# A change to a kernel

A Trainium2 kernel in Tile. Each change is traced through the code before it is run; then its result is given, and at the end why.

## The inputs

From the reference program:

~~~python
D_MODEL = 1024
BATCH = 1
SEQ = 256
DEPTH = 2
GRID_W = 64
CTX_LEN = 256
HEAD_DIM = 64
N_BRANCH = 4
BRANCH_W = 512
Q_BLOCK = 128
ROPE_BASE = 10000.0
EPS = 1e-6
NEG = -1e30
WIN_HEADS = 8
WIN_KV_HEADS = 2
WIN_RADIUS = 128
WIN_BLOCK = 128
DIF_HEADS = 4
DIF_QK_DIM = 64
DIF_V_DIM = 128
NAT_HEADS = 8
NAT_WIN_ROWS = 8
NAT_WIN_COLS = 16
MLA_HEADS = 8
MLA_NOPE = 64
MLA_ROPE = 32
MLA_V = 64
MLA_Q_LORA = 256
MLA_KV_LORA = 128
N_EXPERTS = 16
N_GROUPS = 4
TOP_K = 2
D_EXPERT = 512
MOE_BLOCK = 256
IN_SIZES = (WIN_HEADS * HEAD_DIM, WIN_KV_HEADS * HEAD_DIM, WIN_KV_HEADS * HEAD_DIM,
            DIF_HEADS * 2 * DIF_QK_DIM, DIF_HEADS * 2 * DIF_QK_DIM, DIF_HEADS * DIF_V_DIM,
            NAT_HEADS * HEAD_DIM, NAT_HEADS * HEAD_DIM, NAT_HEADS * HEAD_DIM,
            MLA_Q_LORA, MLA_KV_LORA + MLA_ROPE, N_BRANCH * D_MODEL)
D_IN = sum(IN_SIZES)
kernel_name = 'hybrid_gated_mixers_grouped_moe_diffusion_block'
~~~

The reference program's inputs, by name, type and shape:

~~~text
x: float32 [1, 256, 1024]
c: float32 [1, 1024]
ctx: float32 [1, 256, 1024]
c_ctx: float32 [1024]
ada_w: float32 [2, 1024, 6144]
ada_b: float32 [2, 6144]
norm1_g: float32 [2, 1024]
norm2_g: float32 [2, 1024]
w_in: float32 [2, 1024, 8352]
win_q_norm: float32 [2, 64]
win_k_norm: float32 [2, 64]
win_sink: float32 [2, 8]
dif_q_norm: float32 [2, 64]
dif_k_norm: float32 [2, 64]
dif_lambda: float32 [2, 4, 64]
dif_subln: float32 [2, 128]
nat_q_norm: float32 [2, 64]
nat_k_norm: float32 [2, 64]
nat_rpb: float32 [2, 8, 15, 31]
mla_q_a_norm: float32 [2, 256]
mla_wq_b: float32 [2, 256, 768]
mla_kv_a_norm: float32 [2, 128]
mla_wkv_b: float32 [2, 128, 1024]
mla_q_norm: float32 [2, 96]
mla_k_norm: float32 [2, 96]
w_branch: float32 [2, 4, 512, 1024]
w_out: float32 [2, 1024, 1024]
router_w: float32 [1024, 16]
router_b: float32 [16]
moe_w1: float32 [2, 16, 1024, 512]
moe_w3: float32 [2, 16, 1024, 512]
moe_w2: float32 [2, 16, 512, 1024]
~~~

## The kernel

This version passes the check below. Parts that the changes do not touch are left out, as marked.

~~~python
import math
from contextlib import ExitStack
import numpy as np
import concourse.bass as bass
import concourse.tile as tile
from concourse import mybir
from concourse._compat import with_exitstack
F32 = mybir.dt.float32
F32R = mybir.dt.float32r
BF16 = mybir.dt.bfloat16
I32 = mybir.dt.int32
AF = mybir.ActivationFunctionType
OP = mybir.AluOpType
AX = mybir.AxisListType
PSUM = bass.MemoryType.PSUM
DRAM = bass.MemoryType.DRAM
P = 128
D = 1024
KT = D // P
L = 2
NE = 16
F = 512
EPS = 1e-6
# ... lines 24 to 29 left out
SM = [("wqn", 64), ("wkn", 64), ("dqn", 64), ("dkn", 64), ("nqn", 64), ("nkn", 64),
      ("mqn", 96), ("mkn", 96), ("mqa", 256), ("mkva", 128), ("sub", 128),
      ("sink", 8), ("rb", 16)]
SMO = {}
_o = 0
for _n, _w in SM:
    SMO[_n] = (_o, _w)
    _o += _w
NSM = _o
CS = [("ident", 128), ("natm", 64), ("cos", 64), ("sin", 64), ("cosm", 32), ("sinm", 32),
      ("iota", 128), ("encg", 4), ("pidx", 1), ("cv", 32)]
CSO = {}
_o = 0
for _n, _w in CS:
    CSO[_n] = (_o, _w)
    _o += _w
NCS = _o
def shape_constants():
    c = np.zeros((P, NCS), np.float32)
    def put(name, v):
        o, w = CSO[name]
        c[:, o:o + w] = v
    p = np.arange(P)[:, None]
    j = np.arange(P)[None, :]
    put("ident", (p == j))
    col = np.arange(P) % 64
    st = np.clip(col - 8, 0, 48)[:, None]
    cc = np.arange(64)[None, :]
    put("natm", np.where((cc >= st) & (cc < st + 16), 0.0, NEG))
    for dim, cn, sn in ((64, "cos", "sin"), (32, "cosm", "sinm")):
        t = np.arange(256)
        q = dim // 4
        inv = np.exp(np.float32(-math.log(10000.0)) * np.arange(q, dtype=np.float32) / np.float32(q)).astype(np.float32)
        rows = (t // 64).astype(np.float32)[:, None]
        cols = (t % 64).astype(np.float32)[:, None]
        ang = np.concatenate([rows * inv, cols * inv], 1).astype(np.float32)
        h = dim // 2
        put(cn, np.cos(ang).reshape(2, P, h).transpose(1, 0, 2).reshape(P, 2 * h))
        put(sn, np.sin(ang).reshape(2, P, h).transpose(1, 0, 2).reshape(P, 2 * h))
    put("iota", j)
    put("encg", 4.0 - np.arange(4)[None, :])
    put("pidx", p)
    t, k = np.arange(4)[None, None, :], np.arange(2)[None, :, None]
    cv = np.zeros((P, 2, 4, 4), np.float32)
    cv[..., 0], cv[..., 1] = 128.0 * (t + 4 * k) - NOROW, np.arange(P)[:, None, None]
    cv[..., 2], cv[..., 3] = 128.0 * t - NOROW, 128.0 * (t + 2 * k) - NOROW
    put("cv", cv.reshape(P, 32))
    return c
class Stream:
    def __init__(self, nc, pool, tag, cap, width, hl=None):
        self.nc, self.pool, self.tag, self.cap, self.width = nc, pool, tag, cap, width
        self.pieces, self.sub = [], []
        self.nd = self.ns = self.live = 0
        self.hlb = hl
        self.lim = self.slim = 1 << 30
        self.spare = []
    def add(self, loads, kts, w, split=True):
        i = len(self.pieces)
        self.pieces.append(dict(loads=loads, kts=kts, w=w, raw=None, hl={}, left=kts, s0=len(self.sub)))
        if split:
            g = max(1, min(kts, 512 // w))
            self.pieces[i]["g"] = g
            for k in range(0, kts, g):
                self.sub.append((i, k))
        return i
    def issue(self):
        while self.nd < min(len(self.pieces), self.lim) and (self.live < self.cap or self.spare):
# ... lines 97 to 100 left out
            if pc["own"]:
                tiles = [self.pool.tile([P, self.width], F32, name="raw", tag=self.tag, bufs=BUFS[self.tag])]
# ... lines 103 to 105 left out
            pc["raw"] = tiles
# ... lines 107 to 115 left out
    def _split(self, upto):
        while self.ns <= min(upto, len(self.sub) - 1):
            i, k = self.sub[self.ns]
# ... lines 119 to 122 left out
            if pc["raw"] is None:
                return
            w, g = pc["w"], pc["g"]
            n = self.width // len(pc["raw"])
            raw = pc["raw"][k * w // n][:, k * w % n:k * w % n + g * w]
            hi = self.pool.tile([P, 512], F32R, name="whi", tag="whi", bufs=BUFS["whi"])
            lo = self.pool.tile([P, 512], F32R, name="wlo", tag="wlo", bufs=BUFS["whi"])
            self.hlb(hi[:, :g * w], lo[:, :g * w], raw, self.ns)
            for q in range(g):
                pc["hl"][k + q] = (hi[:, q * w:(q + 1) * w], lo[:, q * w:(q + 1) * w])
# ... lines 133 to 135 left out
            self.ns += 1
    def hl(self, i, k, ahead=True):
        pc = self.pieces[i]
        s = pc["s0"] + k // pc["g"]
        self._split(s)
        if ahead:
            self._split(s + BUFS["whi"] - 1)
        self.issue()
        return pc["hl"][k]
    def raw(self, i):
        self.issue()
# ... lines 147 to 153 stand in the diff
BUFS = {"whi": 4, "b8": 7, "t4": 10, "t2": 12, "qp": 8, "yh": 2}
@with_exitstack
def kernel_body(ctx: ExitStack, tc: tile.TileContext, a, out, dbg=None, depth=L):
    nc = tc.nc
    dbg = dbg or {}
    ctx.enter_context(tc.manual_schedule(engines={mybir.EngineType.SP}))
    gp = ctx.enter_context(tc.tile_pool(name="gp", bufs=1))
    psp = ctx.enter_context(tc.tile_pool(name="psp", bufs=1, space=PSUM))
    dr = ctx.enter_context(tc.tile_pool(name="dr", bufs=1, space=DRAM))
    mm = nc.tensor.matmul
    tp = nc.tensor.transpose
    act = nc.scalar.activation
    V = nc.vector
    G = nc.gpsimd
# ... lines 168 to 170 left out
    def acc(name="acc"):
        return psp.tile([P, 512], F32, name=name, tag="acc", bufs=4)
    def psS(i):
        return psp.tile([P, 512], F32, name=f"S{i}", tag=f"S{i}", bufs=1)
    def psT():
        return psp.tile([P, 512], F32, name="T", tag="T", bufs=2)
    def b8(name="b8"):
        return gp.tile([P, 2048], F32, name=name, tag="b8", bufs=BUFS["b8"])
    def b8r(name):
        return gp.tile([P, 2048], F32R, name=name, tag="b8", bufs=BUFS["b8"])
    def t4(name="t4"):
        return gp.tile([P, 1024], F32, name=name, tag="t4", bufs=BUFS["t4"])
    def t2(name="t2"):
        return gp.tile([P, 512], F32, name=name, tag="t2", bufs=BUFS["t2"])
    def t2r(name):
        return gp.tile([P, 512], F32R, name=name, tag="t2", bufs=BUFS["t2"])
    def small(n=8):
        return gp.tile([P, n], F32, name="sml", tag=f"sml{n}", bufs=16)
    def r2(lo):
        t = "yl" if lo else "yh"
        return gp.tile([P, 512], F32R, name=t, tag=t, bufs=BUFS["yh"])
    def pmul(o, i, s, s2=1.0):
        G.tensor_scalar(o, i, s, s2, op0=OP.mult, op1=OP.mult)
    QX = V.tensor_copy
    ev = [0]
    def evac(o, i):
        ev[0] += 1
        if ev[0] % 2:
            act(o, i, AF.Copy)
        else:
            V.tensor_copy(o, i)
    def parts(hi, lo, src):
        act(hi, src, AF.Copy)
        V.tensor_tensor(lo, src, hi, op=OP.subtract)
    def transposes(src, kts):
        pt = psT()
        for k, kt in enumerate(kts):
            tp(pt[:, k * P:(k + 1) * P], src[:, kt * P:(kt + 1) * P], ident)
        return pt
    def mm3(o, s, whl, start, stop):
        mm(o, s[0], whl[0], start=start, stop=False)
        mm(o, s[0], whl[1], start=False, stop=False)
        mm(o, s[1], whl[0], start=False, stop=stop)
    cst = gp.tile([P, NCS], F32, name="cst")
    nc.sync.dma_start(cst, a["consts"])
    def C(name):
        o, w = CSO[name]
        return cst[:, o:o + w]
    ident = C("ident")
# ... lines 220 to 230 left out
    wm = Stream(nc, gp, "b8", 0, 2048, moe_parts)
    modd = [dr.tile([2, 6 * D], F32, name=f"mod{l}") for l in range(L)]
    xd = dr.tile([512, D], F32, name="xd")
    NT = [4 if l < depth - 1 else 2 for l in range(depth)]
    h2d = [dr.tile([NT[l] * P, D], F32, name=f"h2d{l}") for l in range(depth)]
    fd = [dr.tile([2 * NT[l] * P, D], F32, name=f"fd{l}") for l in range(depth)]
    lsw = [dr.tile([NE, P], F32, name=f"lsw{l}") for l in range(depth)]
    lst = [dr.tile([2 * NE, P], I32, name=f"lst{l}") for l in range(depth)]
    AB = [[gp.tile([P, 2, KT], F32, name=f"A{l}"), gp.tile([P, 2, KT], F32, name=f"B{l}")] for l in range(L)]
    AB2 = [[gp.tile([P, 2, KT], F32, name=f"A2{l}"), gp.tile([P, 2, KT], F32, name=f"B2{l}")] for l in range(L)]
    ada_ids, IDS, E_IDS = {}, [dict() for _ in range(L)], {}
# ... lines 242 to 266 left out
    def plan_branch(l, n, j):
        ids = IDS[l].setdefault(("b", n, j), [])
        wb = a["w_branch"][l][n]
        cs = slice(j * 512, j * 512 + 512)
# ... lines 271 to 289 left out
    def plan_expert(l, e, which):
# ... lines 291 to 296 left out
        else:
            for k0 in range(0, 4, 2):
                raw = a["moe_w2"][l][e][k0 * P:(k0 + 2) * P, :].rearrange("(k p) n -> p k n", p=P)
# ... lines 300 to 379 left out
    def ada_round(l, r, final=None, bank=None, nxt=None):
        st = {}
        def step(kt):
# ... lines 383 to 389 left out
            raw = wa.raw(ada_ids[l, r][kt])
# ... lines 391 to 411 left out
        pt = psT()
# ... lines 413 to 415 left out
    def ada0(c):
        pm = psT()
        for h in range(2):
            raw = wa.raw(2 * c + h)
# ... lines 420 to 427 left out
        pt = transposes(ms, range(4))
# ... lines 429 to 434 left out
        A_, B_ = AB[0]
# ... lines 436 to 455 left out
    nhalf = gp.tile([P, 16], F32, name="nhalf")
    V.memset(nhalf, -0.5)
    def rstd_of(ss, n, scale):
        r = small()[:, :n]
        G.tensor_scalar(r, ss, scale, EPS, op0=OP.mult, op1=OP.add)
        G.tensor_tensor(r, r, nhalf[:, :n], op=OP.pow)
        return r
# ... lines 463 to 510 left out
    def attention_layer(l, T, hT):
        ctxq = l < depth - 1
        QT = list(range(4 if ctxq else 2))
# ... lines 514 to 531 left out
        def norm_heads(x, H, hd, ct, stt, rot0):
# ... lines 533 to 535 left out
            ss = small()
# ... lines 537 to 564 left out
        def qk_post(nats, tiles, H, gname, dst, lo=None):
# ... lines 566 to 652 left out
        def dif_slots(operands, Vt, yT):
# ... lines 654 to 669 left out
            def pv(h, t):
# ... lines 671 to 676 left out
                ss = small()
# ... lines 678 to 723 left out
                    w["V"] = gp.tile([P, 512], F32, name="wV", tag="wV").rearrange("p (t n) -> p t n", t=4)
# ... lines 725 to 727 left out
                V.tensor_copy(w["V"][:, t, :], ps[:, P:2 * P])
# ... lines 729 to 749 left out
        def stage_qkv(pre, gq, gk, br):
# ... lines 751 to 782 left out
            def bias(pi, t):
# ... lines 784 to 791 left out
        def stage_mla():
# ... lines 793 to 804 left out
            def p1(t):
                n = nats["ma", t]
                sq = t2("sq")
                ss = small()
# ... lines 809 to 847 left out
                    V.tensor_copy(w["V"][:, t, hf * 256:(hf + 1) * 256].rearrange("p (h d) -> p h d", h=4), pv[:, :, 64:128])
# ... lines 849 to 863 left out
            def slots(hf):
                def ops(pi, tok, ks):
                    h0 = 2 * pi % 4
                    r = []
                    for i in range(2):
                        q, k = Q[hf][0:96, h0 + i, tok], [v[0:96, h0 + i, ks] for v in K[hf]]
                        hi, lo = (qp()[0:96] for _ in range(2))
# ... lines 871 to 916 left out
    for t in range(4):
        xt = t4("xt")
# ... lines 919 to 928 left out
    for t in range(4):
        xn = t4("xn")
        ss = small()
        act(xn, xts[t], AF.Square, accum_out=ss[:, 0:1])
        r = rstd_of(ss[:, 0:1], 1, 1.0 / D)
        V.tensor_scalar(xn, xts[t], r, None, op0=OP.mult)
        for half in range(2):
# ... lines 936 to 939 left out
    def h0(kt):
        hf = t2("hf")
        x_ = xnT[kt // 4][:, kt % 4]
        A_, B_ = AB[0]
# ... lines 944 to 973 left out
    rw = gp.tile([P, KT, NE], F32, name="rw")
    tri_b = gp.tile([P, P], BF16, name="tri_b")
    iota = C("iota")
    V.tensor_scalar(tri_b, iota, C("pidx"), None, op0=OP.is_gt)
    winm = gp.tile([P, 2, P], BF16, name="winm")
    V.tensor_scalar(winm[:, 0], iota, C("pidx"), NEG, op0=OP.is_gt, op1=OP.mult)
    V.tensor_scalar(winm[:, 1], iota, C("pidx"), NEG, op0=OP.is_lt, op1=OP.mult)
    ones_b = gp.tile([P, P], BF16, name="ones_b")
    V.memset(ones_b, 1.0)
    for l in range(depth):
        last = l == depth - 1
        nT = NT[l]
        QT = list(range(nT))
        ns = 1 if last else 2
# ... lines 988 to 1024 left out
        else:
            z = t4("z")
            G.memset(z, 0.0)
# ... lines 1028 to 1033 left out
        if last:
# ... lines 1035 to 1049 left out
        if last:
# ... lines 1051 to 1055 left out
        wm.lim = E_IDS[l, NE - 1, 2][-1][-1][0] + 1
        wm.cap = 5
        wm.issue()
        if not last:
# ... lines 1060 to 1065 left out
        for half in range(2):
            for t in QT:
                pt = transposes(mt[t], range(half * 4, half * 4 + 4))
                o = [hT[i][:, half * 4:half * 4 + 4, t * P:(t + 1) * P] for i in range(2)]
                parts(o[0], o[1], pt.rearrange("p (k n) -> p k n", k=4))
        mark(f"wout {l}")
        def rt(shape, name, dt=F32):
            return gp.tile([P] + shape, dt, name=name, tag=name)
        def bc(s, c0, name):
            g = t4(name)
            nc.sync.dma_start(g, bass.AP(tensor=modd[l].tensor, offset=modd[l].offset + s * 6 * D + c0, ap=[[0, P], [1, D]]))
            return g
        wm.cap = 7
        wm.issue()
        ws.cap = 2
        xt = {}
        for t in QT:
            xt[t] = t4("xt")
            s = ((a["x"] if t < 2 else a["ctx"])[(t % 2) * P:(t % 2 + 1) * P, :]) if l == 0 else xd[t * P:(t + 1) * P, :]
            nc.sync.dma_start(xt[t], s)
        g1 = [bc(s, 2 * D, "g1") for s in range(ns)]
        rwA = rt([ns, KT, NE], "rwA")
        lb = rt([ns, NE], "lb")
        pt = psT()
        for s in range(ns):
            V.tensor_tensor(rwA[:, s], rw, AB2[l][0][:, s, :, None].to_broadcast([P, KT, NE]), op=OP.mult)
            bb = t4("bb").rearrange("p (k n) -> p k n", k=KT)
            V.tensor_copy(bb, AB2[l][1][:, s, :, None].to_broadcast([P, KT, P]))
            for k in range(KT):
                mm(pt[:, s * NE:(s + 1) * NE], bb[:, k], rw[:, k], start=k == 0, stop=k == KT - 1)
        V.tensor_copy(lb, pt[:, :ns * NE].rearrange("p (s e) -> p s e", s=ns))
        lgp = {}
        lg = rt([nT, NE], "lg")
        rr, hp, sss = {}, {}, {}
        def finish(t, j, ps):
            s = t // 2
            if j == 0:
                sss[t] = small()
            ss = sss[t]
            tmp, sq = t2("tmp"), t2("sq")
            cs = slice(j * 512, (j + 1) * 512)
# ... lines 1107 to 1112 stand in the diff
            pt = transposes(xt[t], range(j * 4, j * 4 + 4))
            xT = t2("xT")
            act(xT, pt, AF.Copy)
# ... lines 1116 to 1145 stand in the diff
                whl = ws.hl(*IDS[l]["o", p, j][k])
                for i in range(2):
                    tok = slice((2 * p + i) * P, (2 * p + i + 1) * P)
                    mm3(ps[i], (hT[0][:, k, tok], hT[1][:, k, tok]), whl, k == 0, k == KT - 1)
            return [lambda k=k: step(k) for k in range(KT)], [lambda i=i: finish(2 * p + i, j, ps[i]) for i in range(2)]
        todo = []
        for p in range(nT // 2):
            for j in range(2):
                steps, fin = products(p, j)
                for n, f in enumerate(steps):
                    f()
                    if n % 2 and todo:
                        todo.pop(0)()
                todo += fin
                if j == 1:
# ... lines 1161 to 1167 stand in the diff
            norms()
        if not last:
            w2 = gp.tile([P, 4096], F32, name="w2", tag="hT1")
            wm.spare = [[w2[:, 0:2048]], [w2[:, 2048:4096]]] + [[t2("w2") for _ in range(4)] for _ in range(SP2)] + [[t4("w2") for _ in range(2)] for _ in range(SP4)]
            wm.issue()
        def to_slots(blk, src, c):
            lp = psT()
            r = rsel
            if blk:
                r = rt([2, nT], "rblk")
                V.tensor_scalar(r, rsel, -float(blk * CAP), None, op0=OP.add)
            R = gp.tile([P, 2, 512], BF16, name="R", tag="t2", bufs=BUFS["t2"])
            n = 0
            for k in range(2):
                Rk = R[:, k, :nT * P].rearrange("p (t s) -> p t s", t=nT)
                V.tensor_tensor(Rk, iota[:, None, :].to_broadcast([P, nT, P]), r[:, k, :, None].to_broadcast([P, nT, P]), op=OP.is_equal)
                for t in range(nT):
                    mm(lp[:, 0:c * NE], Rk[:, t], src[:, k, t], start=n == 0, stop=n == 2 * nT - 1)
                    n += 1
            return lp
        def wlist(blk, wl):
            lp = to_slots(blk, mvw, 3)
            V.tensor_reduce(wl, lp[:, 0:3 * NE].rearrange("p (c e) -> p e c", c=3), axis=AX.X, op=OP.add)
        def lists(blk, gi, si):
# ... lines 1192 to 1194 left out
            pc = rt([NE], "pc")
# ... lines 1196 to 1198 left out
        def gather(g, ix):
            G.indirect_dma_start(out=g, out_offset=None, in_=h2d[l], in_offset=bass.IndirectOffsetOnAxis(ap=ix, axis=0),
                                 bounds_check=nT * P - 1, oob_is_err=False)
        def scatter(yt, ix):
            G.indirect_dma_start(out=fd[l], out_offset=bass.IndirectOffsetOnAxis(ap=ix, axis=0), in_=yt, in_offset=None,
                                 bounds_check=2 * nT * P - 1, oob_is_err=False)
        def x_parts(g, slot, xe):
# ... lines 1206 to 1214 stand in the diff
            act(s1, h1, AF.Silu)
            V.scalar_tensor_tensor(s1, s1, w, h3, op0=OP.mult, op1=OP.mult)
            return s1
        def a_parts(s1, own=None):
            pt = transposes(s1, range(4))
            ah, al = own or (r2(0), r2(1))
            parts(ah, al, pt)
            return ah.rearrange("p (k n) -> p k n", k=4), al.rearrange("p (k n) -> p k n", k=4)
        def y_out(py, yt=None):
            yt = yt or t4("yt")
            act(yt[:, 0:512], py[0], AF.Copy)
            act(yt[:, 512:1024], py[1], AF.Copy)
            return yt
        fs = {}
        def load_f(t):
            f = b8("yg").rearrange("p (k n) -> p k n", k=2)
            nc.sync.dma_start(f, fd[l].rearrange("(k t p) n -> t p k n", k=2, p=P)[t])
            for j in range(2):
                cs = slice(j * 512, (j + 1) * 512)
                G.tensor_tensor(f[:, 0, cs], f[:, 0, cs], f[:, 1, cs], op=OP.add)
            fs[t] = f[:, 0]
        def y_parts(py):
# ... lines 1237 to 1247 stand in the diff
                for oht, yp in terms:
                    for q in range(2):
                        mm(ps, oht[:, t * P:(t + 1) * P], yp[j][q], start=i == 0, stop=i == n - 1)
                        i += 1
                cs = slice(j * 512, (j + 1) * 512)
                if t in fs:
                    tmp = fs[t][:, cs]
# ... lines 1255 to 1262 stand in the diff
            nblk = -(-nT * P // CAP)
            if nblk > 1:
                mxr = nc.values_load(mxi[0:1, 0:1], min_val=0, max_val=nT * P)
                with tc.If(mxr > CAP):
# ... lines 1267 to 1275 stand in the diff
                            lists(blk, ix_, sx_)
                            wlist(blk, wx_)
                            nc.sync.dma_start(lsw[l].rearrange("e p -> p e"), wx_)
# ... lines 1279 to 1285 stand in the diff
                            for k, f in enumerate((xg, raw)):
                                nc.sync.dma_start(f, fd[l].rearrange("(k t p) n -> k t p n", k=2, p=P)[k][t])
                            V.tensor_tensor(xg, xg, raw, op=OP.add)
                            V.tensor_tensor(xg, xg, g2[t // 2], op=OP.mult)
                            V.tensor_tensor(xt[t], xt[t], xg, op=OP.add)
        mark(f"route {l}")
        sc = rt([nT, NE], "sc")
# ... lines 1293 to 1299 stand in the diff
                        rbt.rearrange("p (g u) -> p g u", g=4)[:, None].to_broadcast([P, nT, 4, 4]), op=OP.add)
        def diag(v, step, n, m):
            return bass.AP(tensor=v.tensor, offset=v.offset, ap=[list(v.ap[0]), list(v.ap[1]), [step, n], [1, m]])
        wk = t2("wk")
        pr = wk[:, 0:nT * 36].rearrange("p (t i d) -> p t i d", i=3, d=3)
        V.tensor_tensor(pr, bi[:, :, 0:3, None].to_broadcast([P, nT * 4, 3, 3]), diag(bi[:, :, 1:4], 1, 3, 3), op=OP.add)
        g4 = rt([2, nT * 4], "g4")
        V.tensor_reduce(g4[:, 0], pr.rearrange("p t i d -> p t (i d)"), axis=AX.X, op=OP.max)
        gb = t2("gb")[:, 0:nT * 84].rearrange("p (t d w) -> p t d w", d=3, w=7)
        G.memset(gb[:, :, :, 0:3], 0.0)
        V.tensor_tensor(gb[:, :, :, 3:7], diag(bi[:, :, 1:5], 1, 3, 4), bi[:, :, None, 0:4].to_broadcast([P, nT * 4, 3, 4]), op=OP.is_gt)
        df = wk[:, 144:144 + nT * 48].rearrange("p (t i d) -> p t i d", i=4, d=3)
        gbf = gb.rearrange("p t d w -> p t (d w)")
        V.tensor_tensor(df.rearrange("p t i d -> p t d i"), gb[:, :, :, 3:7], diag(gbf[:, :, 2:6], 6, 3, 4), op=OP.subtract)
        cn = rt([nT * 4, 4], "cn")
        V.tensor_reduce(cn, df, axis=AX.X, op=OP.add)
        V.tensor_tensor(cn, cn, C("encg")[:, None, :].to_broadcast([P, nT * 4, 4]), op=OP.subtract)
        gs = g4[:, 0].rearrange("p (t g) -> p t g", t=nT)
        eqg = g4[:, 1].rearrange("p (t g) -> p t g", t=nT)
        t1 = rt([2, nT], "t1")
        def bcl(v, n):
            return v[:, :, None].to_broadcast([P, nT, n])
        encg = C("encg")[:, None, :].to_broadcast([P, nT, 4])
        V.tensor_reduce(t1[:, 0], gs, axis=AX.X, op=OP.max)
        V.tensor_tensor(eqg, gs, bcl(t1[:, 0], 4), op=OP.is_equal)
        V.tensor_tensor(eqg, eqg, encg, op=OP.mult)
        V.tensor_reduce(t1[:, 1], eqg, axis=AX.X, op=OP.max)
        gsel = rt([nT, 4], "gsel", BF16)
        V.tensor_tensor(gsel, encg, bcl(t1[:, 1], 4), op=OP.is_equal)
        if last:
            xe = new_hT()
        else:
            xt2 = gp.tile([P, KT, 2, 2 * P], F32R, name="xe", tag="hT0")
            xe = xt2[:, :, 0], xt2[:, :, 1]
        wsl = rt([NE], "wsl")
        rk = acc("rk")
        mx = rt([2], "mx")
        mxi = rt([1], "mxi", I32)
        def ranks(M, w):
            for t in range(nT):
                for t0 in range(t):
                    mm(rk[:, t * w:(t + 1) * w], ones_b, M[:, t0], start=t0 == 0, stop=False)
                mm(rk[:, t * w:(t + 1) * w], tri_b, M[:, t], start=t == 0, stop=True)
            for t in range(nT):
                mm(rk[:, 256:256 + w], ones_b, M[:, t], start=t == 0, stop=t == nT - 1)
            return rk[:, :nT * w].rearrange("p (t e) -> p t e", t=nT)
        def largest(w):
            V.tensor_reduce(mx[:, 0:1], rk[:, 256:256 + w], axis=AX.X, op=OP.max)
            V.tensor_copy(mxi, mx[:, 0:1])
        if last:
            rank = ranks(gsel, 4)
            gpos = rt([nT], "gpos")
            rkm = rt([2, nT, 4], "rkm")
            V.tensor_scalar(rkm[:, 1], gsel, -BIG, BIG, op0=OP.mult, op1=OP.add)
            V.tensor_tensor(rkm[:, 0], rkm[:, 1], rank, op=OP.add)
            OH = gp.tile([P, nT, 512], F32R, name="OH", tag="t4", bufs=BUFS["t4"])
            for t in range(nT):
                V.tensor_tensor(OH[:, t].rearrange("p (g s) -> p g s", g=4), iota[:, None, :].to_broadcast([P, 4, P]),
                                rkm[:, 0, t, :, None].to_broadcast([P, 4, P]), op=OP.is_equal)
            V.tensor_tensor(rkm[:, 1], rank, gsel, op=OP.mult)
            V.tensor_reduce(gpos, rkm[:, 1], axis=AX.X, op=OP.add)
# ... lines 1361 to 1380 stand in the diff
        for o, v, op in ((M, -2.5, OP.is_lt), (oh[:, 0], -4.0, OP.is_equal), (oh[:, 1], -3.0, OP.is_equal)):
            V.scalar_tensor_tensor(o.rearrange("p t (g u) -> p (t g) u", g=4), cn, v, gsb, op0=op, op1=OP.mult)
        eq = rt([nT, NE], "eq")
        rsel = rt([2, nT], "rsel")
        if not last:
            rank = ranks(M, NE)
            ro = wk[:, 336:336 + 2 * nT * NE].rearrange("p (k t e) -> p k t e", k=2, t=nT)
            V.tensor_tensor(ro, oh, rank[:, None].to_broadcast([P, 2, nT, NE]), op=OP.mult)
            V.tensor_reduce(rsel, ro, axis=AX.X, op=OP.add)
            rkm = rt([nT, NE], "rkm")
# ... lines 1391 to 1395 left out
        mv = rt([2, nT, 3, NE], "mv", BF16)
        mvw = rt([2, nT, 3, NE], "mvw", BF16)
        c0 = 0 if nT == 4 else 1
        cv = C("cv").rearrange("p (k t c) -> p k t c", k=2, t=4)[:, :, 0:nT, c0:c0 + 3]
        for k in range(2):
            V.tensor_tensor(mv[:, k], oh[:, k, :, None, :].to_broadcast([P, nT, 3, NE]), cv[:, k, :, :, None].to_broadcast([P, nT, 3, NE]), op=OP.mult)
        if not last:
            def one_hots(es, name):
# ... lines 1404 to 1406 left out
                for t0 in range(0, nT, per):
                    o = gp.tile([P, per, w], F32R, name=name, tag="t2", bufs=BUFS["t2"])
                    for t in range(t0, t0 + per):
                        for q, e in enumerate(es):
                            V.tensor_scalar(o[:, t - t0, q * P:(q + 1) * P], iota, -BIG, rkm[:, t, e:e + 1], op0=OP.add, op1=OP.is_equal)
                        r.append(o[:, t - t0])
                return r
            idx = rt([NE], "idx", I32)
            sdx = rt([NE], "sdx", I32)
            lists(0, idx, sdx)
            xgs = [t4("xg") for _ in range(2)]
            for g in xgs:
                G.memset(g, 0.0)
        if not last:
            for e in range(2):
                gather(xgs[e % 2], idx[:, e:e + 1])
        wd = rt([nT, NE], "wd")
        wn = rt([2, nT], "wn")
        V.tensor_tensor(wd, sc, M, op=OP.mult)
        V.tensor_reduce(wn[:, 0], wd, axis=AX.X, op=OP.add)
        V.reciprocal(wn[:, 1], wn[:, 0])
        V.tensor_tensor(wd, wd, bcl(wn[:, 1], NE), op=OP.mult)
        if not last or nT * P > CAP:
            wp = rt([nT, 3, NE], "wp", BF16)
            V.tensor_copy(wp[:, :, 0], wd)
            V.tensor_tensor(eq, wd, wp[:, :, 0], op=OP.subtract)
            V.tensor_copy(wp[:, :, 1], eq)
# ... lines 1434 to 1447 stand in the diff
            wlist(0, wsl)
        act(t1[0:1, 1, 0:1], t1[0:1, 1, 0:1], AF.Silu)
        wm.cap = 7
        wm.issue()
# ... lines 1452 to 1461 stand in the diff
                        if which == 0 and k == 1 and i >= 1:
                            aT[i - 1] = a_parts(s1s[i - 1])
                        if which == 0 and k == 4:
                            while late:
                                late.pop(0)()
                        if which == 0 and k == 4 and i + 1 < NE and not last:
                            x_parts(xgs[(i + 1) % 2], (i + 1) % 2, xe)
                            if i + 3 < NE:
                                gather(xgs[(i + 1) % 2], idx[:, i + 3:i + 4])
                s1s[i] = act_in(h13[0], h13[1], wsl[:, i:i + 1])
            else:
                aT[i - 1] = a_parts(s1s[i - 1])
            if i >= 1:
                e = i - 1
                first, end = (e % 4 == 0, e % 4 == 3) if last else (True, True)
                if first:
                    py = [psS(0), psS(1)]
                for k in range(4):
                    for j in range(2):
                        mm3(py[j], (aT[e][0][:, k], aT[e][1][:, k]), wm.hl(*E_IDS[l, e, 2][k][j]), first and k == 0, end and k == 3)
# ... lines 1482 to 1488 stand in the diff
                        g2.extend(bc(s, 5 * D, "g2") for s in range(ns))
                        oht = []
                        for q in range(NC):
                            o = one_hots([NE - NC + q], "OHe")
                            pt = psT()
                            for t in range(nT):
                                tp(pt[:, t * P:(t + 1) * P], o[t].bitcast(F32), ident)
                            ot = gp.tile([P, 512], F32R, name="oht", tag="t2", bufs=BUFS["t2"])
                            evac(ot, pt)
                            oht.append(ot)
                        terms = []
                else:
                    q = e - (NE - NC)
                    terms.append((oht[q], y_parts(py)))
        while late:
            late.pop(0)()
        wm.cap = 0
        if not last:
            for t in QT[:2]:
# ... lines 1508 to 1510 left out
        ws.issue()
        if not last:
            for t in QT[2:]:
                load_f(t)
        if not last:
            wa.cap = 0
# ... lines 1517 to 1526 stand in the diff
            A_, B_ = AB[l + 1]
            xn = t4("xn")
            ss = small()
            act(xn, xt[t], AF.Square, accum_out=ss[:, 0:1])
            act(xn, xt[t], AF.Copy, scale=rstd_of(ss[:, 0:1], 1, 1.0 / D))
            for half in range(2):
                pt = transposes(xn, range(half * 4, half * 4 + 4))
                hf = t2("hf")
                for k in range(4):
                    kt = half * 4 + k
                    o, i_ = hf[:, k * P:(k + 1) * P], pt[:, k * P:(k + 1) * P]
                    if k != 3:
                        act(o, i_, AF.Identity, scale=A_[:, s, kt:kt + 1], bias=B_[:, s, kt:kt + 1])
                    else:
                        V.tensor_scalar(o, i_, A_[:, s, kt:kt + 1], B_[:, s, kt:kt + 1], op0=OP.mult, op1=OP.add)
                ks = slice(half * 4, half * 4 + 4)
                parts(hT[0][:, ks, t * P:(t + 1) * P], hT[1][:, ks, t * P:(t + 1) * P], hf.rearrange("p (k n) -> p k n", k=4))
def overflow_expert(nc, a, l, e, lst, lsw, rt, raw, xg, at, gather, scatter, x_halves, xo, act_in, a_parts, y_out, r2, parts, mm3, acc, psS):
    ix = rt([2], "ix", I32)
    nc.sync.dma_start(ix[:, 0:1], lst[bass.ds(e, 1), :].rearrange("o p -> p o"))
    nc.sync.dma_start(ix[:, 1:2], lst[bass.ds(e + NE, 1), :].rearrange("o p -> p o"))
    wl = rt([1], "owe")
    nc.sync.dma_start(wl, lsw[bass.ds(e, 1), :].rearrange("o p -> p o"))
    gather(xg, ix[:, 0:1])
    xe = [[v.rearrange("p (k n) -> p k n", k=4) for v in h] for h in xo]
    x_halves(xg, xe)
    def weights(w, rows):
        n = 1024 // rows
        for k0 in range(0, w.shape[2] * w.shape[3] // (P * 1024)):
            nc.sync.dma_start(raw.rearrange("p (k n) -> p k n", k=n),
                              w[l][bass.ds(e, 1), k0 * n * P:(k0 + 1) * n * P, :].rearrange("o (k p) n -> p (o k) n", p=P))
            for q in range(2):
                hi, lo = r2(0), r2(1)
                parts(hi, lo, raw[:, q * 512:(q + 1) * 512])
                yield hi, lo
    h13 = [acc("h1"), acc("h3")]
    for which in range(2):
        for k, whl in enumerate(weights(a["moe_w1"] if which == 0 else a["moe_w3"], 512)):
            mm3(h13[which], (xe[k // 4][0][:, k % 4], xe[k // 4][1][:, k % 4]), whl, k == 0, k == KT - 1)
    aT = a_parts(act_in(h13[0], h13[1], wl), at)
    py = [psS(0), psS(1)]
    for i, whl in enumerate(weights(a["moe_w2"], 1024)):
        k, j = i // 2, i % 2
        mm3(py[j], (aT[0][:, k], aT[1][:, k]), whl, k == 0, k == 3)
    scatter(y_out(py, xg), ix[:, 1:2])
_DIRECT = ['x', 'c', 'ctx', 'c_ctx', 'ada_w', 'ada_b', 'norm1_g', 'norm2_g', 'w_in', 'dif_lambda', 'mla_wq_b', 'mla_wkv_b',
           'w_branch', 'w_out', 'router_w', 'moe_w1', 'moe_w3', 'moe_w2']
def layout(inputs):
    f = {k: np.ascontiguousarray(np.asarray(inputs[k])) for k in inputs}
    arrays = {k: f[k] for k in _DIRECT}
    arrays['x'] = f['x'].reshape(256, D)
    arrays['ctx'] = f['ctx'].reshape(256, D)
# ... lines 1579 to 1605 left out
~~~

## The check

Each version is built for the chip and then run in the instruction-level simulator with its race detector on. The run must end, and the outputs must be finite and agree with the reference within bounds. A version can fail by a data race, a semaphore race, a deadlock, NaN or inf, wrong values, a read of memory that it has not written, or a refusal by the build. The simulator fills memory that was never written with NaN and refuses most reads of bytes that still belong to an earlier tile. Tile gives a tile its slot at its first write; tiles of one tag take their slots in the order in which the code first writes them, while other ready work may be reordered; a deadlock over slots is found when the kernel is built.

## Change 1, to the kernel above

~~~diff
--- before.py
+++ after.py
@@ -147,7 +147,7 @@
         return self.pieces[i]["raw"][0]
     def done(self, i):
         self.live -= 1
-SP2, SP4 = 0, 1
+SP2, SP4 = 1, 1
 ADA_ORDER = ((1, 0), (0, 1), (0, 2), (1, 1), (1, 2))
 NC = 2
 ADA_AT = {"S1": (1, 3, 12, 1), "S2": (2, 2, 20, 1)}
@@ -1107,6 +1107,7 @@
             V.tensor_tensor(tmp, ps, g1[s][:, cs], op=OP.mult)
             V.tensor_tensor(xt[t][:, cs], xt[t][:, cs], tmp, op=OP.add)
             act(sq, xt[t][:, cs], AF.Square, accum_out=ss[:, j:j + 1])
+            G.tensor_scalar(ss[:, 2 + j:3 + j], ss[:, j:j + 1], 1.0 / D, ss[:, 2:3] if j else EPS, op0=OP.mult, op1=OP.add)
             if t not in lgp:
                 lgp[t] = psS(t % 2)
             u = lgp[t][:, 0:NE]
@@ -1116,30 +1117,27 @@
             for k in range(4):
                 mm(u, xT[:, k * P:(k + 1) * P], rwA[:, s, j * 4 + k], start=j == 0 and k == 0, stop=j == 1 and k == 3)
             if j == 1:
-                V.tensor_tensor(ss[:, 2:3], ss[:, 0:1], ss[:, 1:2], op=OP.add)
-                rr[t] = rstd_of(ss[:, 2:3], 1, 1.0 / D)
+                rr[t] = ss[:, 4:5]
+                G.tensor_tensor(rr[t], ss[:, 3:4], nhalf[:, 0:1], op=OP.pow)
                 V.scalar_tensor_tensor(lg[:, t], u, rr[t], lb[:, s], op0=OP.mult, op1=OP.add)
-        def second_norm(t, A2, B2, need):
+        def second_norm(t):
+            if last:
+                hp[t] = [tuple(gp.tile([P, 512], F32R, name="hp", tag="t2", bufs=BUFS["t2"]) for _ in range(2)) for _ in range(2)]
+                for half in range(2):
+                    x_ = xt[t][:, half * 512:half * 512 + 512]
+                    act(hp[t][half][0], x_, AF.Copy, scale=rr[t])
+                    V.scalar_tensor_tensor(hp[t][half][1], x_, rr[t], hp[t][half][0], op0=OP.mult, op1=OP.subtract)
+                return
             h2 = t4("h2")
             for half in range(2):
                 hs = slice(half * 512, half * 512 + 512)
-                V.scalar_tensor_tensor(h2[:, hs], xt[t][:, hs], rr[t], A2[:, hs], op0=OP.mult, op1=OP.mult)
-                G.tensor_tensor(h2[:, hs], h2[:, hs], B2[:, hs], op=OP.add)
+                V.scalar_tensor_tensor(h2[:, hs], xt[t][:, hs], rr[t], A2[t // 2][:, hs], op0=OP.mult, op1=OP.mult)
+                G.tensor_tensor(h2[:, hs], h2[:, hs], B2[t // 2][:, hs], op=OP.add)
             nc.scalar.dma_start(h2d[l][t * P:(t + 1) * P, :], h2)
-            if not need:
-                return
-            if t < 2 and not last:
-                w = [gp.tile([P, 1024], F32R, name="hp", tag="t4", bufs=BUFS["t4"]) for _ in range(2)]
-                hp[t] = [tuple(w[i][:, half * 512:half * 512 + 512] for i in range(2)) for half in range(2)]
-            else:
-                hp[t] = [tuple(gp.tile([P, 512], F32R, name="hp", tag="t2", bufs=BUFS["t2"]) for _ in range(2)) for _ in range(2)]
-            for half in range(2):
-                parts(hp[t][half][0], hp[t][half][1], h2[:, half * 512:half * 512 + 512])
         def hpk(t, k, i):
             return hp[t][k // 4][i][:, (k % 4) * P:(k % 4 + 1) * P]
         A2, B2 = {}, {}
         np_ = nT // 2
-        need = last
         def products(p, j):
             ps = [acc() for _ in range(2)]
             def step(k):
@@ -1161,7 +1159,7 @@
                     def norms(p=p):
                         A2[p], B2[p] = bc(p % ns, 4 * D, "A2"), bc(p % ns, 3 * D, "B2")
                     if p == 0:
-                        todo += [norms] + [lambda t=t: second_norm(t, A2[t // 2], B2[t // 2], need) for t in QT[:np_]]
+                        todo += ([] if last else [norms]) + [lambda t=t: second_norm(t) for t in QT[:np_]]
         for f in todo:
             f()
         if nT > 2:
@@ -1206,9 +1204,14 @@
             s = slice(slot * P, (slot + 1) * P)
             ks = [slice(half * 4, half * 4 + 4) for half in range(2)]
             x_halves(g, [[v[:, k, s] for v in xe[:2]] for k in ks])
-        def x_halves(g, dst):
+        def x_halves(g, dst, hf=None):
             for half in range(2):
                 pt = transposes(g, range(half * 4, half * 4 + 4))
+                if hf is not None:
+                    for k in range(4):
+                        kt = half * 4 + k
+                        V.tensor_scalar(hf[:, k * P:(k + 1) * P], pt[:, k * P:(k + 1) * P], AB2[l][0][:, 0, kt:kt + 1], AB2[l][1][:, 0, kt:kt + 1], op0=OP.mult, op1=OP.add)
+                    pt = hf
                 parts(*dst[half], pt.rearrange("p (k n) -> p k n", k=4))
         def act_in(h1, h3, w):
             s1 = t2("s1")
@@ -1237,11 +1240,15 @@
             r = []
             for j in range(2):
                 hi, lo = (gp.tile([P, 512], F32R, name="yp", tag="t2", bufs=BUFS["t2"]) for _ in range(2))
-                parts(hi, lo, py[j])
+                y = py[j]
+                if last:
+                    y = t2("yg")
+                    V.tensor_tensor(y, py[j], g2[0][:, j * 512:(j + 1) * 512], op=OP.mult)
+                parts(hi, lo, y)
                 r.append((hi, lo))
             return r
-        def combine(t, terms):
-            for j in range(2):
+        def combine(t, terms, js=range(2)):
+            for j in js:
                 ps = acc("f")
                 n = 2 * len(terms)
                 i = 0
@@ -1255,8 +1262,7 @@
                     V.tensor_tensor(tmp, ps, tmp, op=OP.add)
                     (G if j else V).tensor_tensor(tmp, tmp, g2[t // 2][:, cs], op=OP.mult)
                 else:
-                    tmp = t2("tmp")
-                    V.tensor_tensor(tmp, ps, g2[t // 2][:, cs], op=OP.mult)
+                    tmp = ps
                 V.tensor_tensor(xt[t][:, cs], xt[t][:, cs], tmp, op=OP.add)
         g2 = [bc(0, 5 * D, "g2")] if last else []
         def overflow():
@@ -1267,9 +1273,14 @@
                     xg, raw = t4("xg"), t4("raw")
                     at, xo = [t2r("at") for _ in range(2)], [[t2r("xo") for _ in range(2)] for _ in range(2)]
                     G.memset(xg, 0.0)
+                    hf = None
                     if last:
+                        hf = t2("hf")
                         for t in range(2 * nT):
                             nc.sync.dma_start(fd[l][t * P:(t + 1) * P, :], xg)
+                        for t in QT:
+                            V.tensor_scalar(raw, xt[t], rr[t], None, op0=OP.mult)
+                            nc.sync.dma_start(h2d[l][t * P:(t + 1) * P, :], raw)
                     ix_, sx_, wx_ = rt([NE], "oidx", I32), rt([NE], "osdx", I32), rt([NE], "owl")
                     for blk in range(1, nblk):
                         with tc.If(mxr > blk * CAP):
@@ -1279,7 +1290,7 @@
                             nc.sync.dma_start(lst[l][0:NE, :].rearrange("e p -> p e"), ix_)
                             nc.sync.dma_start(lst[l][NE:2 * NE, :].rearrange("e p -> p e"), sx_)
                             with tc.For_i(0, NE, 1) as e:
-                                overflow_expert(nc, a, l, e, lst[l], lsw[l], rt, raw, xg, at, gather, scatter, x_halves, xo, act_in, a_parts, y_out,
+                                overflow_expert(nc, a, l, e, lst[l], lsw[l], rt, raw, xg, at, gather, scatter, lambda g, dst: x_halves(g, dst, hf), xo, act_in, a_parts, y_out,
                                                 r2, parts, mm3, acc, psS)
                     if last:
                         for t in QT:
@@ -1293,7 +1304,7 @@
         act(sc, lg, AF.Sigmoid)
         if last:
             for t in QT[np_:]:
-                second_norm(t, A2[t // 2], B2[t // 2], need)
+                second_norm(t)
         bi = rt([nT * 4, 7], "bi")
         G.memset(bi[:, :, 4:7], -3e38)
         V.tensor_tensor(bi.rearrange("p (t g) u -> p t g u", t=nT)[:, :, :, 0:4], sc.rearrange("p t (g u) -> p t g u", g=4),
@@ -1361,20 +1372,21 @@
             largest(4)
         if not last:
             for t in QT[np_:]:
-                second_norm(t, A2[t // 2], B2[t // 2], need)
+                second_norm(t)
         if last:
             for k in range(KT):
-                for i in range(2):
-                    pt = psT()
-                    for t in range(nT):
-                        mm(pt, hpk(t, k, i), OH[:, t], start=t == 0, stop=t == nT - 1)
-                    evac(xe[i][:, k], pt)
-            OHT = gp.tile([P, 4, nT * P], F32R, name="OHT", tag="t4", bufs=BUFS["t4"])
-            for g in range(4):
-                pt = psT()
+                pt = psT() if k % 2 else acc("pt")
                 for t in range(nT):
-                    tp(pt[:, t * P:(t + 1) * P], OH[:, t, g * P:(g + 1) * P].bitcast(F32), ident)
-                evac(OHT[:, g], pt[:, :nT * P])
+                    for i in range(2):
+                        mm(pt, hpk(t, k, i), OH[:, t], start=t == 0 and i == 0, stop=t == nT - 1 and i == 1)
+                hf = t2("hf")
+                A_, B_ = (v[:, 0, k:k + 1] for v in AB2[l])
+                if k % 2:
+                    act(hf, pt, AF.Identity, scale=A_, bias=B_)
+                else:
+                    V.tensor_scalar(hf, pt, A_, B_, op0=OP.mult, op1=OP.add)
+                act(xe[0][:, k], hf, AF.Copy)
+                (V if k % 2 else G).tensor_tensor(xe[1][:, k], hf, xe[0][:, k], op=OP.subtract)
         oh = rt([2, nT, NE], "oh")
         M = rt([nT, NE], "M", BF16)
         gsb = gsel.rearrange("p t g -> p (t g)")[:, :, None].to_broadcast([P, nT * 4, 4])
@@ -1434,14 +1446,21 @@
             V.tensor_tensor(wp[:, :, 2], eq, wp[:, :, 1], op=OP.subtract)
             for k in range(2):
                 V.tensor_tensor(mvw[:, k], oh[:, k, :, None, :].to_broadcast([P, nT, 3, NE]), wp, op=OP.mult)
-        if last:
+        OHT = []
+        def group_tables():
             pw = psT()
             for g in range(4):
                 for t in range(nT):
                     mm(pw[:, 4 * g:4 * g + 4], OH[:, t, g * P:(g + 1) * P].bitcast(F32), wd[:, t, 4 * g:4 * g + 4], start=t == 0, stop=t == nT - 1)
             V.tensor_copy(wsl, pw[:, 0:NE])
-            overflow()
-        else:
+            o = gp.tile([P, 4, nT * P], F32R, name="OHT", tag="t4", bufs=BUFS["t4"])
+            for g in range(4):
+                pt = psT()
+                for t in range(nT):
+                    tp(pt[:, t * P:(t + 1) * P], OH[:, t, g * P:(g + 1) * P].bitcast(F32), ident)
+                evac(o[:, g], pt[:, :nT * P])
+                OHT.append(o[:, g])
+        if not last:
             overflow()
             x_parts(xgs[0], 0, xe)
             gather(xgs[0], idx[:, 2:3])
@@ -1452,10 +1471,14 @@
         mark(f"moe {l}")
         aT, s1s, late = {}, {}, []
         for i in range(NE + 1):
+            if i == 1 and last:
+                overflow()
             if i < NE:
                 s = slice((i % 2) * P, (i % 2 + 1) * P) if not last else slice((i // 4) * P, (i // 4 + 1) * P)
                 h13 = [acc("h1"), acc("h3")]
                 for which in range(2):
+                    if which and i == 0 and last:
+                        group_tables()
                     for k, (pi, kk) in enumerate(E_IDS[l, i, which]):
                         whl = wm.hl(pi, kk)
                         mm3(h13[which], (xe[0][:, k, s], xe[1][:, k, s]), whl, k == 0, k == KT - 1)
@@ -1482,7 +1505,7 @@
                 if last:
                     if end:
                         yp = y_parts(py)
-                        late += [lambda t=t, g=e // 4, yp=yp: combine(t, [(OHT[:, g], yp)]) for t in QT]
+                        late += [lambda t=t, j=j, g=e // 4, yp=yp: combine(t, [(OHT[g], yp)], [j]) for j in range(2) for t in QT]
                 elif e < NE - NC:
                     scatter(y_out(py), sdx[:, e:e + 1])
                     if e == NE - NC - 1:
@@ -1517,10 +1540,12 @@
         mark(f"combine {l}")
         if not last:
             hT = new_hT()
+        if last:
+            for j in range(2):
+                for t in QT:
+                    (nc.sync if t % 2 else nc.scalar).dma_start(out[t * P:(t + 1) * P, j * 512:(j + 1) * 512], xt[t][:, j * 512:(j + 1) * 512])
+            break
         for t in QT:
-            if last:
-                nc.sync.dma_start(out[t * P:(t + 1) * P, :], xt[t])
-                continue
             combine(t, terms)
             nc.sync.dma_start(xd[t * P:(t + 1) * P, :], xt[t])
             s = t // 2
~~~

### Trace

1. Hunks in order.
- H1: `SP2` goes from 0 to 1, so four `t2` tiles join `wm.spare` in layer 0.
- H2: a GpSimd op in `finish` writes `ss[:, 2+j]`.
- H3: `rr[t] = ss[:, 4:5]` by `pow`. In the last layer `second_norm` writes `hp` (tag `t2`) and no longer writes `h2d`.
- H4: `need` is removed.
- H5: `norms` is skipped for p == 0 when `last`.
- H6: `x_halves` takes an optional `hf`.
- H7: `y_parts` multiplies by `g2` when `last`. `combine` takes `js` and adds `ps` directly.
- H8, H9: `overflow` writes `h2d` and passes `hf`.
- H10: call signature.
- H11: the `xe` build sums hi and lo in one PSUM tile (`T` or `acc`), then applies `AB2`.
- H12: the `pw` and `OHT` code moves into `group_tables`.
- H13: `overflow()` runs at i == 1 and `group_tables()` at i == 0, which == 1.
- H14: `late` entries per (j, t).
- H15: output DMAs in halves, then `break`.

2. H2/H3, the statistics. `small()` is [P, 8]. At j=0, `act` writes column 0 and GpSimd writes column 2 = col0/D + EPS. At j=1, column 3 = col1/D + col2, with column 2 as pointer scalar. Column 4 = col3^-0.5. Does any column get read before its write? `sss[t]` is created at j=0 and the `fin` entries are queued j=0 first, so 2 precedes 3 and 3 precedes 4. The value is (s0+s1)/D + EPS, as before. All operands are fp32 in SBUF, which GpSimd may touch. Its neighbours are GpSimd ops on the same partitions and the same tile, a tracked read-after-write.

3. Lifetime of `rr[t]`. It now pins `ss` until `overflow` at i == 1. Tag `sml8` has 16 slots. `finish` now takes one per token tile instead of two, and the printed expert loop calls no `small()`. The count cannot reach 16 there.

4. H3/H11, values in the last layer (nT=2, ns=1, np_=1). hi = round(x·r) and lo = x·r − hi, both from `xt[t]`. `mm(pt, hpk(t,k,i), OH[:, t])` gives [128 features of block k, 512 slots], one full bank. `start` is set only at (t=0, i=0) and `stop` at (1, 1): four matmuls, one group. Features lie on partitions, which matches `AB2[l][0][:, 0, k:k+1]`; `rwA` uses the same layout against `rw[:, k]`. Empty slots now hold B instead of 0. Their `wsl` is 0, because their column of `OH` is zero, so `act_in` yields 0 there from finite values. For even k the subtraction runs on G, and `hf` and `xe` are both SBUF. For odd k it runs on V. No printed passing line has GpSimd writing an F32R output (`moe_parts` is left out), and the Trainium skill does not say whether that is refused.

5. `acc` slots in H11 (4 slots). `rk = acc("rk")` is live until `largest(4)`, which precedes the loop. `acc("pt")` is taken at k=0, 2, 4, 6, and each is freed by its VectorE read. At most `rk` and three `pt` are held, and none waits on later work.

6. H5. With `last`, `A2` and `B2` stay empty and `second_norm` returns before reading them. The trailing `norms()` sits under `if nT > 2`, false for nT=2. In layer 0 (np_=2), t=0,1 use `A2[0]`, loaded by the queued `norms`. t=2,3 use `A2[1]`, loaded by the trailing call.

7. H7, the gate. When `last`, `g2 = [bc(0, 5*D, "g2")]` exists before the expert loop. `py[j]` is [slots, 512 features] and `g2` is broadcast over partitions, so scaling commutes with the one-hot matmul. The instruction has one PSUM input. In `combine`, `xt += ps` also has one PSUM input. Could layer 0 reach the `else` and lose the gate? `load_f(t)` is printed for `QT[2:]`. The body of the `QT[:2]` loop is left out, so `fs[0]` and `fs[1]` are not shown filled. The last layer calls no `load_f`, so it always takes the new branch.

8. H12/H13, order of writes and reads.
- `wsl` is written in `group_tables` at i=0, which=1, and first read by `act_in(..., wsl[:, 0:1])` after the `which` loop.
- `group_tables` uses only `psT` (2 slots), each evacuated by an op that needs nothing later. The `h1` group is in another tile, and two live PSUM tiles hold different banks.
- `OHT[g]` is first read after e=3, when the list has 4 entries.
- `late` has 4 entries per group. They are drained at k=4 of i=5, 9, 13, and the last set by the final `while`. Each takes one `acc("f")` beside `h1`, with the unwritten `h3` holding no slot yet.

9. H8, does `overflow` read the right `xt`? `raw = xt[t]·rr[t]` must see `xt` before any `combine`. The first `combine` runs at i=5 and `overflow` at i=1, so the order holds. The later add of the overflow result to `xt` commutes with the combines. `h2d` is written in the same `If` before `gather` reads it. `x_halves` applies A and B into `hf` after the transposes. `mv`, `mvw` and `rsel` precede it.

10. H13, slots at the `If`. The block is scheduled as one unit, so whatever is live across it keeps its slot.
- `acc`: `h1` and `h3` of i=0 are read by `act_in`, traced earlier, so they are released.
- `S0`/`S1`: `py` is first taken later in trip i=1, and `lgp` is finished.
- `T` and `yh`/`yl`: none is live, since `a_parts(s1s[0])` comes at k=1 after the block.
- `t2`: `s1s[0]` is live. Inside are `at` 2, `xo` 4, `hf` 1, `R` or `s1` 1–2. The total is at most 10 of 12, and the 8 `hp` are now free.
- `t4`: `xt` 2, `g2`, `OHT` live, plus `xg` and `raw`, gives 6 of 10.
- `whi`: split-ahead tiles stay live, but `overflow_expert` uses `r2`.
The value of `CAP` is left out, so whether this block is built for nT=2 is unknown.

11. `t2` at H11 and `y_parts`. In H11, 8 `hp`, `wk`, `gb` (finished after `df`) and one or two `hf` fit in 12. `wk` has no later use when `last`. In `y_parts`, 4 `yp`, 2 short-lived `yg` and up to 2 `s1` make 8.

12. H1, `t2` in layer 0. Four spare tiles are held until their weights are split. In routing, `wk` and `gb` bring the count to 6. In `overflow`, `at` 2, `xo` 4, `R`/`s1` 1–2 and the 4 spares give 11–12, as `wk` ends at `ro` and `gb` at `df`. That reaches the limit without passing it. The lines that consume spares are left out. `_split` handles a list of tiles: n = 2048 // 4 = 512 and g·w ≤ 512, so at w=512 piece k maps to tile k, columns 0:512. At the tail, `oht` 2, `yp` 8, `s1` and `OHe` come long after the spares, unless they are recycled unseen.

13. H15. Four DMAs write disjoint [128, 512] parts of `out`, each after the last `combine` on that half of `xt`. `break` leaves the layer loop on its final trip, skipping the next-layer norm.

14. Weighing. No printed line gives a certain fault. The open risks, in order, are a `t2` slot deadlock in layer 0 (12 of 12 in step 12), a refusal of the `If` placed amid live tiles or of the GpSimd F32R write, and the unseen `load_f` for t=0,1. The riskiest new access is the read of `xt[t]` in `overflow`. It is closed by `if i == 1 and last: overflow()` standing ahead of the first `late.pop(0)()` with entries, at i=5. The forecast is a pass.

Verdict before the run: it passes the check (chance of passing: 66 in 100).

### Result

The version deadlocked.

~~~text
DeadlockException: Deadlock detected!
Tile whi_9364 (needed by I-9366, InstActivation from kernel.py::226) is waiting for a slot of tag 'whi' (without tag= or offset=, a tile's tag is its name) of pool 'gp' (bufs=4); all of that tag's slots are held by whi_9343, whi_9347, whi_9351, whi_9355.
Tile R_8504 (needed by I-8487, BassTileConditionalBlock from kernel.py::1272) is waiting for a slot of tag 't2' of pool 'gp' (bufs=12); only 4 of that tag's slots are held (by w2_8347, w2_8348, w2_8349, w2_8350), but this control-flow block can't start until as many are free as its body uses.
If the tiles on a line above must be live at the same time, raise bufs= for their tag or give some of them another tag.
  line 1627, in kernel: with _tile.TileContext(nc, schedule_with_timeline_sim=True) as tc:
~~~

## Trying a fix

The message puts `R_8504`, tag `t2`, inside the conditional block, which waits for its body's slots. Of 12, four are held by `w2_8347` to `w2_8350`, so the body needs more than the remaining eight. With `SP2` at 1, `wm.issue()` fills those four before routing. They are released only after their weights are split. The `whi` line, four of four held, is the other end: expert products need `xe`, and `x_parts(xgs[0], 0, xe)` follows `overflow()`. Thus the splits wait for products behind the block, and the block waits for the spares. Step 12 summed live tiles to 12, but the block reserves its body's slots together. The repair must first write the `t2` spares after the block; adding them behind `overflow()` keeps all four and `SP2 = 1`. The last layer adds none.

~~~diff
--- before.py
+++ after.py
@@ -1167,5 +1167,5 @@
         if not last:
             w2 = gp.tile([P, 4096], F32, name="w2", tag="hT1")
-            wm.spare = [[w2[:, 0:2048]], [w2[:, 2048:4096]]] + [[t2("w2") for _ in range(4)] for _ in range(SP2)] + [[t4("w2") for _ in range(2)] for _ in range(SP4)]
+            wm.spare = [[w2[:, 0:2048]], [w2[:, 2048:4096]]] + [[t4("w2") for _ in range(2)] for _ in range(SP4)]
             wm.issue()
         def to_slots(blk, src, c):
@@ -1463,4 +1463,5 @@
         if not last:
             overflow()
+            wm.spare += [[t2("w2") for _ in range(4)] for _ in range(SP2)]
             x_parts(xgs[0], 0, xe)
             gather(xgs[0], idx[:, 2:3])
~~~

No `w2` tile of tag `t2` is written before the layer 0 block, so the block gets the twelve slots it had before the change. The spares are then filled by the later `wm.issue()`. Remaining risks are any unseen recycling of spares, whose four slots may meet `oht` and `yp` at the tail, and the last layer's block, where `s1s[0]` plus a body of likely 10 or 11 must fit in 12. These hidden faults keep the forecast only moderately favourable. Chance of passing: 66 in 100.

The patched version passed the check.

The run confirms that holding the four `t2` spares across the layer 0 block caused the deadlock; the patch cures the fault and was not run on a chip. It gives up filling those spares before routing. "The repair must first write the `t2` spares after the block" is too strong: a body using fewer `t2` tiles might also fit. That spares are released only after splitting, and the forecast's "10 or 11", rest on left-out lines.

## Why change 1 failed

The rule that decides the case here is, as the message puts it for tag `t2`: the block made by `with tc.If(mxr > CAP):` "can't start until as many are free as its body uses". Tiles held across it are subtracted first, whatever the order of work inside. Before the change `SP2 = 0` protected the layer 0 `overflow()`: `wm.spare` held no `t2` tile when the block was reached.

On a chip. The build stops while the instructions are being ordered, so no program exists and nothing reaches a chip.

The trace in hindsight. Step 12 reached the place and closed it wrongly: "That reaches the limit without passing it." It allowed the body 7–8 slots from tiles live at one moment, although step 10 had noted that the block is scheduled as one unit. The message puts the body's use above 8; it does not say whether it counts allocations or a peak. Printed lines give 8 allocations for one `blk`: `at` 2, `xo` 4, the `R` of `wlist` and `s1`. Left-out `lists` and any further `blk` would add to that.

Step 12 said that the spares are held until their weights are split, but never asked what the split needs: `whi` slots, likely drained by `mm3` calls written after `overflow()`. Step 14 ranked this risk first and still forecast a pass.

Step 10 counts live tiles in the same way: its "at most 10 of 12" would be at least 11 by allocation if `lists` takes an `R`. The patched version passed with that block unchanged, so whatever was built there fits; the run does not show which count is right.

To carry over. When a change holds more tiles of a tag across a `tc.If` block, compare the free slots, as a cautious check, with all the other tiles of that tag that the block's body may use (a shortage is a risk, not a certain deadlock), since a hand count of the live peak can come out too low. Check also whether the held tiles can be released before the block runs.
